# Transformer layer with stick-breaking and dilated attention, gated feed-forward and embedding gate

A Trainium2 kernel in Tile, and a series of changes to it. Each change is traced through the code, then its result is given.

Each GEMM streams weights from HBM on the sync queue into `wraw`, splits them into `whi` and `wlo`, and forms three float32r products per K chunk into `pm` tiles in PSUM, which `evac` then empties. Attention work is cut into small closures held in the deque `pending`; every GEMM step calls `tick`, which looks only at `pending[0]` and emits it if it is ready, so head work is interleaved with the projections. For each of four head groups, `project_T` evacuates a `kT` and a `qT` projection into `nat` tiles (two slots) and queues their transposes first, then `project_v` follows. The output projection begins while the queue is still being drained; its evacuation, the feed-forward and the gate come after the queue has been drained and the attention pools closed. Semaphores and slots follow from tracked tile accesses: tiles of one tag get their slots in the order in which the code first writes them.

## The inputs

The reference program's inputs, by name, type and shape:

~~~text
x: float32 [1, 256, 2048]
p: float32 [1, 1, 256, 256]
ln_mix_pre: float32 [1, 2048]
w_in: float32 [1, 2048, 6144]
ln_head: float32 [1, 2048]
w_out: float32 [1, 2048, 2048]
ln_mix_post: float32 [1, 2048]
rel_bias: float32 [32, 8]
ln_ffn_pre: float32 [1, 2048]
w_gate_up: float32 [1, 2048, 11264]
w_down: float32 [1, 5632, 2048]
ln_ffn_post: float32 [1, 2048]
ln_pli: float32 [1, 2048]
w_pli_gate: float32 [1, 2048, 2048]
w_pli_proj: float32 [1, 256, 2048]
~~~

## The kernel

This version passes the check below.

~~~python
import math
from collections import deque
from contextlib import ExitStack, nullcontext
import concourse.bass as bass
import concourse.tile as tile
from concourse import mybir
from concourse.masks import make_identity
from concourse._compat import with_exitstack
F32 = mybir.dt.float32
BF16 = mybir.dt.bfloat16
F32R = mybir.dt.float32r
AF = mybir.ActivationFunctionType
ALU = mybir.AluOpType
P = 128
T = 2
D = 2048
KC = D // P
NB = 512
HD = 128
NH = 8
DFF = 5632
EPS = 1e-6
BIG = 1e30
KG = 2
WEIGHT_AHEAD = 200
CHAIN_AHEAD = 1000
TAIL = 2
FRONT = 2
@with_exitstack
def kernel_body(
    ctx: ExitStack,
    tc: tile.TileContext,
    x: bass.AP,
    p: bass.AP,
    ln_mix_pre: bass.AP,
    w_in: bass.AP,
    ln_head: bass.AP,
    w_out: bass.AP,
    ln_mix_post: bass.AP,
    rel_bias: bass.AP,
    ln_ffn_pre: bass.AP,
    w_gate_up: bass.AP,
    w_down: bass.AP,
    ln_ffn_post: bass.AP,
    ln_pli: bass.AP,
    w_pli_gate: bass.AP,
    w_pli_proj: bass.AP,
    xT: bass.AP,
    pT: bass.AP,
    gains: bass.AP,
    onehot: bass.AP,
    addc: bass.AP,
    out: bass.AP,
):
    nc = tc.nc
    x, p, w_in, w_out = x[0], p[0, 0], w_in[0], w_out[0]
    w_gate_up, w_down, w_pli_gate, w_pli_proj = w_gate_up[0], w_down[0], w_pli_gate[0], w_pli_proj[0]
    out = out[0]
    const = ctx.enter_context(tc.tile_pool(name="const", bufs=1))
    wp = ctx.enter_context(tc.tile_pool(name="wp", bufs=4))
    small = ctx.enter_context(tc.tile_pool(name="small", bufs=4))
    dram = ctx.enter_context(tc.tile_pool(name="dram", bufs=1, space=bass.MemoryType.DRAM))
    ps_m = ctx.enter_context(tc.tile_pool(name="ps_m", bufs=4, space=bass.MemoryType.PSUM))
    ps_t = ctx.enter_context(tc.tile_pool(name="ps_t", bufs=2, space=bass.MemoryType.PSUM))
    ps_a = ctx.enter_context(tc.tile_pool(name="ps_a", bufs=2, space=bass.MemoryType.PSUM))
    hT_hi = const.tile([P, KC, T, P], F32R, name="hT_hi")
    hT_lo = const.tile([P, KC, T, P], F32R, name="hT_lo")
    y_sb = const.tile([P, T, D], F32, name="y_sb")
    gpost = const.tile([P, D], F32, name="gpost")
    junk = const.tile([P, NB], BF16, name="junk")
    ident = const.tile([P, P], F32, name="ident")
    gT = const.tile([P, 64], F32, name="gT")
    pT_hi = const.tile([P, 2, T, P], F32R, name="pT_hi")
    pT_lo = const.tile([P, 2, T, P], F32R, name="pT_lo")
    x_v = x.rearrange("(t q) d -> q t d", q=P)
    out_v = out.rearrange("(t q) d -> q t d", q=P)
    def load_w(src, k0, n0, parts=1, gain=None):
        with tc.high_priority(offset=WEIGHT_AHEAD):
            raw = wp.tile([P, KG, NB], F32, name="wraw", bufs=4)
            hi = wp.tile([P, KG, NB], F32R, name="whi", bufs=5)
            lo = wp.tile([P, KG, NB], F32R, name="wlo", bufs=5)
            kp = KG // parts
            for i in range(parts):
                sl = slice(i * kp, (i + 1) * kp)
                k1 = (k0 + i * kp) * P
                nc.sync.dma_start(
                    out=raw[:, sl], in_=src[k1:k1 + kp * P, n0:n0 + NB].rearrange("(c q) n -> q c n", q=P))
            for i in range(parts):
                sl = slice(i * kp, (i + 1) * kp)
                if gain is None:
                    nc.scalar.copy(hi[:, sl], raw[:, sl])
                    nc.vector.tensor_tensor(lo[:, sl], raw[:, sl], hi[:, sl].bitcast(F32), ALU.subtract)
                    continue
                for c in range(i * kp, (i + 1) * kp):
                    g = gT[:, gain + k0 + c:gain + k0 + c + 1]
                    nc.scalar.activation(out=hi[:, c], in_=raw[:, c], func=AF.Copy, scale=g)
                    nc.vector.scalar_tensor_tensor(
                        out=lo[:, c], in0=raw[:, c], scalar=g, in1=hi[:, c].bitcast(F32),
                        op0=ALU.mult, op1=ALU.subtract)
        return hi, lo
    pending = deque()
    clock = [0]
    def tick(n=1):
        for _ in range(n):
            clock[0] += 1
            if pending and pending[0][1]():
                pending.popleft()[0]()
    def later(fn, ready=lambda: True, first=False):
        (pending.appendleft if first else pending.append)((fn, ready))
    def after(n):
        at = clock[0] + n
        return lambda: clock[0] >= at
    class Chunk:
        def __init__(self, aT, src, k0, nk, n0, gain=None):
            self.gain = gain
            self.aT, self.src, self.k0, self.nk, self.n0 = aT, src, k0, nk, n0
            self.pm = [ps_m.tile([P, NB], F32, name="pm") for _ in range(T)]
            self.w = {}
        def load(self, g, parts=1):
            self.w[g] = load_w(self.src, self.k0 + g * KG, self.n0, parts, self.gain)
        def mm(self, t, g):
            a_hi, a_lo = self.aT
            hi, lo = self.w[g]
            for c in range(KG):
                for a, b in ((a_hi, hi), (a_hi, lo), (a_lo, hi)):
                    nc.tensor.matmul(
                        self.pm[t], lhsT=a[:, g * KG + c, t, :], rhs=b[:, c, :],
                        start=g == 0 and c == 0 and a is a_hi and b is hi,
                        stop=g * KG + c == self.nk - 1 and a is a_lo)
        def step(self, g, parts=1):
            self.load(g, parts)
            for t in range(T):
                self.mm(t, g)
            tick()
    def gemm(aT, src, k0, nk, n0, evac, front=0, tail=0, before=None, gain=None):
        c = Chunk(aT, src, k0, nk, n0, gain)
        ng = nk // KG
        for g in range(front):
            c.load(g)
        for t in range(T):
            for g in range(front):
                c.mm(t, g)
        for g in range(front, ng - tail):
            parts = before(g) if before else None
            c.step(g, parts or 1)
        for g in range(ng - tail, ng):
            c.load(g)
        for t in range(T):
            for g in range(ng - tail, ng):
                c.mm(t, g)
            with tc.high_priority(offset=CHAIN_AHEAD) if tail else nullcontext():
                evac(t, c.pm[t])
    nc.scalar.dma_start(out=gT, in_=gains)
    nc.scalar.preload_act_table_set("natural_log_exp_and_others")
    nc.vector.memset(junk, 0.0)
    warm = ps_m.tile([P, NB], F32, name="pm")
    for _ in range(10):
        nc.tensor.matmul(warm, lhsT=junk[:, 0:P], rhs=junk, start=True, stop=True)
    make_identity(nc, ident)
    G_PRE, G_HEAD, G_FFN, G_PLI = 0, 16, 32, 48
    mhalf = const.tile([P, T], F32, name="mhalf")
    nc.gpsimd.memset(mhalf, -0.5)
    def sum_squares():
        ss = small.tile([P, 5], F32, name="ss")
        nc.vector.memset(ss[:, 4:5], EPS)
        return ss
    def rsqrt(ss, n):
        r = small.tile([P, n], F32, name=f"rs{n}")
        nc.gpsimd.tensor_tensor(r, ss, mhalf[:, 0:n], ALU.pow)
        return r
    def token_rs(x_sb, t):
        ss = sum_squares()
        for c in range(4):
            nc.scalar.activation(
                out=junk, in_=x_sb[:, t, c * NB:(c + 1) * NB], func=AF.Square,
                scale=1.0 / math.sqrt(D), accum_out=ss[:, c:c + 1])
        s1 = small.tile([P, 1], F32, name="s1")
        nc.vector.tensor_reduce(s1, ss, axis=mybir.AxisListType.X, op=ALU.add)
        return rsqrt(s1, 1)
    def split_T(x_sb, t, c):
        pt = ps_t.tile([P, NB], F32, name="pt")
        for k in range(4):
            nc.tensor.transpose(
                out=pt[:, k * P:(k + 1) * P], in_=x_sb[:, t, (c * 4 + k) * P:(c * 4 + k + 1) * P], identity=ident)
        ptv = pt.rearrange("q (k m) -> q k m", m=P)
        ks = slice(c * 4, (c + 1) * 4)
        nc.scalar.copy(hT_hi[:, ks, t, :], ptv)
        nc.vector.tensor_tensor(hT_lo[:, ks, t, :], ptv, hT_hi[:, ks, t, :].bitcast(F32), ALU.subtract)
    def post_norm(x_sb, t, ssy):
        s1 = small.tile([P, 1], F32, name="s1")
        nc.vector.tensor_reduce(s1, ssy, axis=mybir.AxisListType.X, op=ALU.add)
        r = rsqrt(s1, 1)
        for c in range(4):
            sl = slice(c * NB, (c + 1) * NB)
            nc.vector.scalar_tensor_tensor(
                out=x_sb[:, t, sl], in0=y_sb[:, t, sl], scalar=r, in1=x_sb[:, t, sl], op0=ALU.mult, op1=ALU.add)
            split_T(x_sb, t, c)
    hT = (hT_hi, hT_lo)
    with tc.tile_pool(name="mixed", bufs=1) as mixed:
        oT_hi = mixed.tile([P, KC, T, P], F32R, name="oT_hi")
        oT_lo = mixed.tile([P, KC, T, P], F32R, name="oT_lo")
        attn = ExitStack()
        mix = attn.enter_context(tc.tile_pool(name="mix", bufs=1, side="right"))
        mix2 = attn.enter_context(tc.tile_pool(name="mix2", bufs=2, side="right"))
        tmp = attn.enter_context(tc.tile_pool(name="tmp", bufs=7, side="right"))
        bias = mix.tile([P, NH, 2 * P], F32, name="bias")
        rs, rsq = [], []
        xT_sb = y_sb.rearrange("q t (k m) -> q (t k) m", m=T * P)
        def load_x(g):
            with tc.high_priority(offset=WEIGHT_AHEAD):
                ks = slice(g * KG, (g + 1) * KG)
                nc.sync.dma_start(out=xT_sb[:, ks], in_=xT[:, ks])
                for kk in range(ks.start, ks.stop):
                    g_col = gT[:, G_PRE + kk:G_PRE + kk + 1]
                    h_hi = hT_hi[:, kk].rearrange("q t m -> q (t m)")
                    nc.scalar.activation(out=h_hi, in_=xT_sb[:, kk], func=AF.Copy, scale=g_col)
                    nc.vector.scalar_tensor_tensor(
                        out=hT_lo[:, kk].rearrange("q t m -> q (t m)"), in0=xT_sb[:, kk], scalar=g_col,
                        in1=h_hi.bitcast(F32), op0=ALU.mult, op1=ALU.subtract)
            return 2 if g < 2 else 1
        late = []
        def load_norm(g):
            if 1 <= g <= 4:
                sl = slice((g - 1) * NB, g * NB)
                with tc.high_priority(offset=WEIGHT_AHEAD):
                    nc.sync.dma_start(out=y_sb[:, :, sl], in_=x_v[:, :, sl])
            if g == 4:
                for t in range(T):
                    r = token_rs(y_sb, t)
                    rq = small.tile([P, 1], F32, name="rsq")
                    nc.vector.tensor_scalar(rq, r, 1.0 / math.sqrt(HD), None, ALU.mult)
                    rs.append(r)
                    rsq.append(rq)
                for evac, t, pm in late:
                    evac(t, pm)
        zmask = mix.tile([P, 3, P], BF16, name="zmask")
        nc.vector.memset(zmask, 0.0)
        for j in (0, 2):
            nc.gpsimd.affine_select(
                out=zmask[:, j, :], in_=zmask[:, j, :], pattern=[[1, P]], base=-1, channel_multiplier=-1,
                compare_op=ALU.is_ge, fill=-BIG)
        ntri = mix.tile([P, P], F32R, name="ntri")
        nones = mix.tile([P, P], F32R, name="nones")
        tri = tmp.tile([P, 3 * P], F32, name="tmp")
        nc.vector.memset(tri[:, 0:P], -1.0)
        nc.vector.tensor_copy(nones, tri[:, 0:P])
        nc.gpsimd.affine_select(
            out=tri[:, 0:P], in_=tri[:, 0:P], pattern=[[-1, P]], base=-1, channel_multiplier=1,
            compare_op=ALU.is_ge, fill=0.0)
        nc.vector.tensor_copy(ntri, tri[:, 0:P])
        mark = [None]
        def project_T(n0, scale, name, before=None):
            box = []
            def evac(t, pm):
                nat = mix2.tile([P, NB], F32, name="nat")
                mark[0] = nc.scalar.activation(out=nat, in_=pm, func=AF.Copy, scale=scale[t]).ins
                def transpose():
                    pt = ps_t.tile([P, NB], F32, name="pt")
                    for h in range(4):
                        nc.tensor.transpose(
                            out=pt[:, h * P:(h + 1) * P], in_=nat[:, h * P:(h + 1) * P], identity=ident)
                    if not box:
                        box.append(mix.tile([P, 2, 4, T, P], F32R, name=name))
                    hi, lo = box[0][:, 0, :, t, :], box[0][:, 1, :, t, :]
                    ptv = pt.rearrange("q (h m) -> q h m", m=P)
                    nc.scalar.copy(hi, ptv)
                    nc.vector.tensor_tensor(lo, ptv, hi.bitcast(F32), ALU.subtract)
                later(transpose, after(2), first=True)
            gemm(hT, w_in, 0, KC, n0, lambda t, pm: evac(t, pm) if rs else late.append((evac, t, pm)),
                 before=before)
            return box
        def project_v(n0):
            box = []
            def evac(t, pm):
                if not box:
                    box.append(mix.tile([P, T, 4, HD], F32, name="v"))
                nc.scalar.activation(
                    out=box[0][:, t].rearrange("q h e -> q (h e)"), in_=pm, func=AF.Copy, scale=rs[t])
            gemm(hT, w_in, 0, KC, n0, evac)
            return box[0]
        def product(out, a, b):
            for i, (u, w) in enumerate(((0, 0), (0, 1), (1, 0))):
                nc.tensor.matmul(out, lhsT=a[u], rhs=b[w], start=i == 0, stop=i == 2)
        def parts(box, h, ts):
            x = box[0]
            if len(ts) == 2:
                return [x[:, i, h].rearrange("q t m -> q (t m)") for i in range(2)]
            return [x[:, i, h, ts[0]] for i in range(2)]
        def values(aT, v, h):
            po = ps_a.tile([P, NB], F32, name="pa")
            nc.tensor.matmul(po[:, 0:P], lhsT=aT[:, 0:P], rhs=v[:, 0, h, :], start=True, stop=True)
            nc.tensor.matmul(po[:, P:2 * P], lhsT=aT[:, P:2 * P], rhs=v[:, 0, h, :], start=True, stop=False)
            nc.tensor.matmul(po[:, P:2 * P], lhsT=aT[:, 2 * P:3 * P], rhs=v[:, 1, h, :], start=False, stop=True)
            return po
        def head_out(po, head, den):
            ss = small.tile([P, T], F32, name="ssh")
            for t in range(T):
                nc.scalar.activation(
                    out=junk[:, 0:P], in_=po[:, t * P:(t + 1) * P], func=AF.Square,
                    scale=1.0 / math.sqrt(HD), accum_out=ss[:, t:t + 1])
            if den is None:
                d2 = small.tile([P, T], F32, name="d2")
                nc.vector.tensor_scalar(d2, ss, EPS, None, ALU.add)
            else:
                d2 = small.tile([P, T], F32, name="d2")
                nc.vector.scalar_tensor_tensor(out=d2, in0=den, scalar=EPS, in1=den, op0=ALU.mult, op1=ALU.mult)
                nc.vector.tensor_tensor(d2, d2, ss, ALU.add)
            r = rsqrt(d2, T)
            o = tmp.tile([P, 3 * P], F32, name="tmp")
            for t in range(T):
                nc.vector.tensor_scalar(
                    o[:, t * P:(t + 1) * P], po[:, t * P:(t + 1) * P], r[:, t:t + 1], None, ALU.mult)
            def finish():
                pt = ps_t.tile([P, NB], F32, name="pt")
                for t in range(T):
                    nc.tensor.transpose(out=pt[:, t * P:(t + 1) * P], in_=o[:, t * P:(t + 1) * P], identity=ident)
                g = gT[:, G_HEAD + head:G_HEAD + head + 1]
                ptv = pt[:, 0:2 * P].rearrange("q (t m) -> q t m", m=P)
                nc.scalar.activation(out=oT_hi[:, head], in_=ptv, func=AF.Copy, scale=g)
                nc.vector.scalar_tensor_tensor(
                    out=oT_lo[:, head], in0=ptv, scalar=g, in1=oT_hi[:, head].bitcast(F32),
                    op0=ALU.mult, op1=ALU.subtract)
            return finish
        def stick_head(q, k, vbox, h, head):
            st = {}
            def logits():
                z = ps_a.tile([P, NB], F32, name="pa")
                product(z[:, 0:2 * P], parts(k, h, [0]), parts(q, h, [0, 1]))
                product(z[:, 2 * P:3 * P], parts(k, h, [1]), parts(q, h, [1]))
                zm = st["zm"] = tmp.tile([P, 3 * P], F32, name="tmp")
                nc.vector.tensor_tensor(zm, z[:, 0:3 * P], zmask.rearrange("q j m -> q (j m)"), ALU.add)
                e = tmp.tile([P, 3 * P], F32, name="tmp")
                nc.vector.scalar_tensor_tensor(out=e, in0=zm, scalar=-1.0, in1=zm, op0=ALU.mult, op1=ALU.min)
                nc.scalar.activation(out=e, in_=e, func=AF.Exp)
                nc.scalar.activation(out=e, in_=e, func=AF.Ln, bias=1.0)
                sp = tmp.tile([P, 3 * P], F32, name="tmp")
                nc.vector.scalar_tensor_tensor(out=sp, in0=zm, scalar=0.0, in1=e, op0=ALU.max, op1=ALU.add)
                sps = st["sp"] = mix2.tile([P, 2, 3 * P], F32R, name="sps", bufs=4)
                nc.scalar.copy(sps[:, 0], sp)
                nc.vector.tensor_tensor(sps[:, 1], sp, sps[:, 0].bitcast(F32), ALU.subtract)
                nc.vector.scalar_tensor_tensor(out=zm, in0=zm, scalar=0.0, in1=e, op0=ALU.min, op1=ALU.subtract)
            def sums():
                zm, sp = st["zm"], st["sp"]
                la = ps_a.tile([P, NB], F32, name="pa")
                for i in range(2):
                    nc.tensor.matmul(la[:, 0:3 * P], lhsT=ntri, rhs=sp[:, i], start=i == 0, stop=False)
                for i in range(2):
                    nc.tensor.matmul(la[:, P:2 * P], lhsT=nones, rhs=sp[:, i, 2 * P:3 * P], start=False, stop=i == 1)
                nc.vector.tensor_tensor(zm, zm, la[:, 0:3 * P], ALU.add)
                nc.scalar.activation(out=zm, in_=zm, func=AF.Exp)
            def out():
                st["f"] = head_out(values(st["zm"], vbox[0], h), head, None)
            return [logits, sums, out, lambda: st["f"]()]
        def dilated_head(q, k, vbox, h, head):
            st = {}
            def logits():
                z = ps_a.tile([P, NB], F32, name="pa")
                product(z[:, 0:P], parts(q, h, [0]), parts(k, h, [0]))
                product(z[:, P:3 * P], parts(q, h, [1]), parts(k, h, [0, 1]))
                lm = st["lm"] = tmp.tile([P, 3 * P], F32, name="tmp")
                m = small.tile([P, T], F32, name="m")
                den = st["den"] = small.tile([P, T], F32, name="den")
                nm = small.tile([P, T], F32, name="nm")
                b = bias[:, head - NH, :]
                for t, sl, bs in ((0, slice(0, P), b[:, P:2 * P]), (1, slice(P, 3 * P), b)):
                    nc.vector.tensor_tensor_reduce(
                        out=lm[:, sl], in0=z[:, sl], in1=bs, op0=ALU.add, op1=ALU.max,
                        scale=1.0, scalar=-3.0e38, accum_out=m[:, t:t + 1])
                nc.vector.tensor_scalar(nm, m, -1.0, None, ALU.mult)
                for t, sl in ((0, slice(0, P)), (1, slice(P, 3 * P))):
                    nc.scalar.activation(
                        out=lm[:, sl], in_=lm[:, sl], func=AF.Exp, bias=nm[:, t:t + 1], accum_out=den[:, t:t + 1])
            def turn():
                lm = st["lm"]
                pt = ps_t.tile([P, NB], F32, name="pt")
                for j in range(3):
                    nc.tensor.transpose(out=pt[:, j * P:(j + 1) * P], in_=lm[:, j * P:(j + 1) * P], identity=ident)
                aT = st["aT"] = tmp.tile([P, 3 * P], F32, name="tmp")
                nc.vector.tensor_copy(aT, pt[:, 0:3 * P])
            def out():
                st["f"] = head_out(values(st["aT"], vbox[0], h), head, st["den"])
            return [logits, turn, out, lambda: st["f"]()]
        def load_bias():
            oh = tmp.tile([P, 3 * P], F32, name="tmp")
            ac = tmp.tile([P, 3 * P], F32, name="tmp")
            line = tmp.tile([P, 3 * P], F32, name="tmp")
            rb = small.tile([32, NH], F32, name="rb", bufs=1)
            with tc.issue_after(mark[0]):
                nc.scalar.dma_start(out=oh[0:32], in_=onehot)
                nc.scalar.dma_start(out=rb, in_=rel_bias)
                nc.scalar.dma_start(out=ac[0:NH], in_=addc)
            with tc.issue_after(mark[0]):
                nc.scalar.dma_start(out=gpost, in_=ln_mix_post.broadcast_to([P, D]))
                pT_sb = mix2.tile([P, NB], F32, name="nat")
                nc.scalar.dma_start(out=pT_sb.rearrange("q (k m) -> q k m", k=2), in_=pT)
            def lines():
                pl = ps_a.tile([P, NB], F32, name="pa")
                nc.tensor.matmul(pl[0:NH, 0:384], lhsT=rb, rhs=oh[0:32], start=True, stop=True)
                nc.vector.tensor_tensor(line[0:NH], pl[0:NH, 0:384], ac[0:NH], ALU.add)
                scratch = dram.tile([NH, P, 384], F32, name="scratch")
                nc.gpsimd.dma_start(out=scratch, in_=line[0:NH].unsqueeze(1).broadcast_to([NH, P, 384]))
                skew = bass.AP(tensor=scratch.tensor, offset=scratch.offset + 127, ap=[[383, P], [P * 384, NH], [1, 2 * P]])
                nc.gpsimd.dma_start(out=bias, in_=skew)
                nc.scalar.copy(pT_hi.rearrange("q k t m -> q (k t m)"), pT_sb)
                nc.vector.tensor_tensor(
                    pT_lo.rearrange("q k t m -> q (k t m)"), pT_sb,
                    pT_hi.rearrange("q k t m -> q (k t m)").bitcast(F32), ALU.subtract)
            later(lines, after(4), first=True)
        W = NH * HD
        for base, attend in ((0, stick_head), (3 * W, dilated_head)):
            for grp in range(2):
                n0 = base + grp * NB
                first = n0 == 0
                k = project_T(n0 + W, rs, "kT", before=load_x if first else None)
                if grp and not base:
                    load_bias()
                q = project_T(n0, rsq, "qT", before=load_norm if first else None)
                vbox = []
                hs = [attend(q, k, vbox, h, (0 if base == 0 else NH) + grp * 4 + h) for h in range(4)]
                for h, i in [(h, i) for i in range(4) for h in range(4)]:
                    later(hs[h][i], (lambda vbox=vbox: bool(vbox)) if i >= 2 else (lambda: True))
                vbox.append(project_v(n0 + 2 * W))
        ssy = [sum_squares() for _ in range(T)]
        x_sb = None
        def evac_out(n, last):
            def evac(t, pm):
                nc.scalar.activation(
                    out=junk, in_=pm, func=AF.Square, scale=1.0 / math.sqrt(D), accum_out=ssy[t][:, n:n + 1])
                sl = slice(n * NB, (n + 1) * NB)
                nc.vector.tensor_tensor(y_sb[:, t, sl], pm, gpost[:, sl], ALU.mult)
                if last:
                    post_norm(x_sb, t, ssy[t])
            return evac
        oT = (oT_hi, oT_lo)
        pair = [Chunk(oT, w_out, 0, KC, n * NB) for n in range(2)]
        ng = KC // KG
        for gs in (range(0, ng - 2), range(ng - 2, ng)):
            for n in range(2):
                for g in gs:
                    pair[n].step(g)
                    if g < ng - 2:
                        tick()
            if gs.start == 0:
                while pending:
                    tick()
                attn.close()
        for n in range(2):
            for t in range(T):
                evac_out(n, False)(t, pair[n].pm[t])
        x_sb = ctx.enter_context(tc.tile_pool(name="xs", bufs=1, side="right")).tile([P, T, D], F32, name="x_sb")
        for c in range(4):
            sl = slice(c * NB, (c + 1) * NB)
            nc.sync.dma_start(out=x_sb[:, :, sl], in_=x_v[:, :, sl])
        for n in range(2, 4):
            gemm(oT, w_out, 0, KC, n * NB, evac_out(n, n == 3), tail=TAIL if n == 3 else 0)
    with tc.tile_pool(name="ffn", bufs=1) as ffn, tc.tile_pool(name="ffn2", bufs=4) as ffn2:
        pp = ffn.tile([P, T, D], F32, name="pp")
        def embed(ns):
            for n in ns:
                def evac(t, pm):
                    nc.scalar.copy(pp[:, t, n * NB:(n + 1) * NB], pm)
                gemm((pT_hi, pT_lo), w_pli_proj, 0, 2, n * NB, evac)
        embed(range(2))
        rs = [token_rs(x_sb, t) for t in range(T)]
        nc.gpsimd.dma_start(out=gpost, in_=ln_ffn_post.broadcast_to([P, D]))
        fT_hi = ffn.tile([P, 24, T, P], F32R, name="fT_hi")
        fT_lo = ffn.tile([P, 24, T, P], F32R, name="fT_lo")
        ssy = [sum_squares() for _ in range(T)]
        for j0, j1 in ((0, 6), (6, 11)):
            for j in range(j0, j1):
                s = [None, None]
                def evac_g(t, pm):
                    s[t] = ffn2.tile([P, NB], F32, name="silu")
                    nc.scalar.activation(out=s[t], in_=pm, func=AF.Silu, scale=rs[t])
                def evac_u(t, pm):
                    nc.vector.scalar_tensor_tensor(
                        out=s[t], in0=pm, scalar=rs[t], in1=s[t], op0=ALU.mult, op1=ALU.mult)
                    pt = ps_t.tile([P, NB], F32, name="pt")
                    for k in range(4):
                        nc.tensor.transpose(
                            out=pt[:, k * P:(k + 1) * P], in_=s[t][:, k * P:(k + 1) * P], identity=ident)
                    ptv = pt.rearrange("q (k m) -> q k m", m=P)
                    ks = slice((j - j0) * 4, (j - j0 + 1) * 4)
                    nc.scalar.copy(fT_hi[:, ks, t, :], ptv)
                    nc.vector.tensor_tensor(fT_lo[:, ks, t, :], ptv, fT_hi[:, ks, t, :].bitcast(F32), ALU.subtract)
                gemm(hT, w_gate_up, 0, KC, j * NB, evac_g, front=FRONT if j == 0 else 0, gain=G_FFN)
                gemm(hT, w_gate_up, 0, KC, DFF + j * NB, evac_u, gain=G_FFN)
            def evac_down(n, part):
                def evac(t, pm):
                    sl = slice(n * NB, (n + 1) * NB)
                    if part == 0:
                        nc.scalar.copy(y_sb[:, t, sl], pm)
                        return
                    nc.vector.tensor_tensor(y_sb[:, t, sl], y_sb[:, t, sl], pm, ALU.add)
                    nc.scalar.activation(
                        out=junk, in_=y_sb[:, t, sl], func=AF.Square, scale=1.0 / math.sqrt(D),
                        accum_out=ssy[t][:, n:n + 1])
                    nc.vector.tensor_tensor(y_sb[:, t, sl], y_sb[:, t, sl], gpost[:, sl], ALU.mult)
                    if n == 3:
                        post_norm(x_sb, t, ssy[t])
                return evac
            part = 0 if j0 == 0 else 1
            for n in range(4):
                gemm((fT_hi, fT_lo), w_down, j0 * 4, (j1 - j0) * 4, n * NB, evac_down(n, part),
                     tail=TAIL if part == 1 and n == 3 else 0)
        embed(range(2, 4))
        rs = [token_rs(x_sb, t) for t in range(T)]
        def evac_gate(n):
            def evac(t, pm):
                pieces = 2 if n == 3 and t == 1 else 1
                w = NB // pieces
                for i in range(pieces):
                    cols = slice(i * w, (i + 1) * w)
                    sl = slice(n * NB + i * w, n * NB + (i + 1) * w)
                    g = ffn2.tile([P, NB], F32, name="silu")
                    nc.scalar.activation(out=g[:, cols], in_=pm[:, cols], func=AF.Sigmoid, scale=rs[t])
                    nc.vector.tensor_tensor(g[:, cols], g[:, cols], pp[:, t, sl], ALU.mult)
                    nc.vector.tensor_tensor(g[:, cols], g[:, cols], x_sb[:, t, sl], ALU.add)
                    nc.sync.dma_start(out=out_v[:, t, sl], in_=g[:, cols])
            return evac
        for n in range(4):
            gemm(hT, w_pli_gate, 0, KC, n * NB, evac_gate(n), gain=G_PLI,
                 front=FRONT if n == 0 else 0, tail=TAIL if n == 3 else 0)
_INS = ['x', 'p', 'ln_mix_pre', 'w_in', 'ln_head', 'w_out', 'ln_mix_post', 'rel_bias',
        'ln_ffn_pre', 'w_gate_up', 'w_down', 'ln_ffn_post', 'ln_pli', 'w_pli_gate', 'w_pli_proj']
_OUTS = [((1, 256, 2048), 'float32')]
def _distance_constants():
    import numpy as np
    onehot = np.zeros((32, 384), np.float32)
    addc = np.full((8, 384), -BIG, np.float32)
    for i in range(384):
        d = 255 - i
        if d < 0:
            continue
        b = d if d < 16 else min(31, 16 + int(np.float32(np.log(np.float32(d) / np.float32(16)))
                                              / np.float32(math.log(128)) * np.float32(16)))
        onehot[b, i] = 1.0
        c = sum(1 for w, r in ((128, 1), (512, 4), (2048, 16)) if d <= w and d % r == 0)
        if c:
            addc[:, i] = np.float32(math.log(c))
    return {"onehot": onehot, "addc": addc}
def _layouts(inputs):
    import numpy as np
    def cols(a):
        a = np.asarray(a)
        return np.ascontiguousarray(a.reshape(a.shape[0], -1, P).transpose(2, 1, 0))
    gains = np.concatenate([cols(inputs[n])[:, :, 0] for n in ("ln_mix_pre", "ln_head", "ln_ffn_pre", "ln_pli")], 1)
    return {"xT": cols(inputs["x"][0]), "pT": cols(inputs["p"][0, 0]), "gains": gains, **_distance_constants()}
def kernel(**inputs):
    import numpy as _np
    import concourse.bacc as _bacc
    import concourse.tile as _tile
    from concourse import mybir as _mybir
    from concourse.bass_utils import run_bass_kernel_spmd as _run
    nc = _bacc.Bacc("TRN2", target_bir_lowering=False, num_devices=1)
    arrays, args = {}, []
    for name, a in [(n, inputs[n]) for n in _INS] + list(_layouts(inputs).items()):
        a = _np.ascontiguousarray(a)
        arrays[f"in_{name}_dram"] = a
        args.append(nc.dram_tensor(f"in_{name}_dram", a.shape, _mybir.dt.from_np(a.dtype), kind="ExternalInput").ap())
    for i, (shape, dtype) in enumerate(_OUTS):
        dt = _mybir.dt.from_np(_np.dtype(dtype))
        args.append(nc.dram_tensor(f"out_{i}_dram", shape, dt, kind="ExternalOutput").ap())
    with _tile.TileContext(nc) as tc:
        kernel_body(tc, *args)
    r = _run(nc, [arrays], core_ids=[0])
    got = tuple(r.results[0][f"out_{i}_dram"] for i in range(len(_OUTS)))
    return got[0]
~~~

## The check

Each version is built for the chip and then run in the instruction-level simulator with its race detector on. The run must end, and the outputs must be finite and agree with the reference within bounds. A version can fail by a data race (a PSUM bank conflict among them), a semaphore race, a deadlock, NaN or inf, wrong values, a read of memory that it has not written, or a refusal by the build. The simulator fills memory that was never written with NaN and refuses most reads of bytes that still belong to an earlier tile. Tile gives a tile its slot at its first write; tiles of one tag take their slots in the order in which the code first writes them, while other ready work may be reordered; a deadlock over slots is found when the kernel is built.

## Change 1, to the kernel above

~~~diff
--- before.py
+++ after.py
@@ -389,10 +389,6 @@
                 nc.scalar.dma_start(out=oh[0:32], in_=onehot)
                 nc.scalar.dma_start(out=rb, in_=rel_bias)
                 nc.scalar.dma_start(out=ac[0:NH], in_=addc)
-            with tc.issue_after(mark[0]):
-                nc.scalar.dma_start(out=gpost, in_=ln_mix_post.broadcast_to([P, D]))
-                pT_sb = mix2.tile([P, NB], F32, name="nat")
-                nc.scalar.dma_start(out=pT_sb.rearrange("q (k m) -> q k m", k=2), in_=pT)
             def lines():
                 pl = ps_a.tile([P, NB], F32, name="pa")
                 nc.tensor.matmul(pl[0:NH, 0:384], lhsT=rb, rhs=oh[0:32], start=True, stop=True)
@@ -401,11 +397,18 @@
                 nc.gpsimd.dma_start(out=scratch, in_=line[0:NH].unsqueeze(1).broadcast_to([NH, P, 384]))
                 skew = bass.AP(tensor=scratch.tensor, offset=scratch.offset + 127, ap=[[383, P], [P * 384, NH], [1, 2 * P]])
                 nc.gpsimd.dma_start(out=bias, in_=skew)
+            later(lines, after(4), first=True)
+        def load_late():
+            pT_sb = y_sb[:, 0, 0:NB]
+            with tc.high_priority(offset=WEIGHT_AHEAD):
+                nc.sync.dma_start(out=gpost, in_=ln_mix_post.broadcast_to([P, D]))
+                nc.sync.dma_start(out=pT_sb.rearrange("q (k m) -> q k m", k=2), in_=pT)
+            def split():
                 nc.scalar.copy(pT_hi.rearrange("q k t m -> q (k t m)"), pT_sb)
                 nc.vector.tensor_tensor(
                     pT_lo.rearrange("q k t m -> q (k t m)"), pT_sb,
                     pT_hi.rearrange("q k t m -> q (k t m)").bitcast(F32), ALU.subtract)
-            later(lines, after(4), first=True)
+            later(split, after(8), first=True)
         W = NH * HD
         for base, attend in ((0, stick_head), (3 * W, dilated_head)):
             for grp in range(2):
@@ -414,6 +417,8 @@
                 k = project_T(n0 + W, rs, "kT", before=load_x if first else None)
                 if grp and not base:
                     load_bias()
+                if grp and base:
+                    load_late()
                 q = project_T(n0, rsq, "qT", before=load_norm if first else None)
                 vbox = []
                 hs = [attend(q, k, vbox, h, (0 if base == 0 else NH) + grp * 4 + h) for h in range(4)]
~~~

The change moves the `gpost` and `pT` loads out of `load_bias` into a new `load_late` on the sync queue, staging `pT` in `y_sb` and queuing `split` first with `after(8)`. Two things are to be checked: whether `y_sb[:, 0, 0:NB]` is free from that DMA until `split` has read it, and whether the `kT` transposes queued behind `split` can release their `nat` slots for the `qT` evacuation.

`load_x` and `load_norm` fill `y_sb` only in the first group, and `token_rs` reads it there at `g == 4`. The next writer is `evac_out`, which the code reaches after `while pending:` has emptied the queue. `split` sits in that queue, so its read of `y_sb[:, 0, 0:NB]` precedes that write and the staging area is free.

The `kT` evacuation has filled both `nat` slots and put its two `transpose` calls at the front of `pending`. `later(split, after(8), first=True)` goes ahead of them. `tick` tests only `pending[0]`, so the eight ticks of the `qT` gemm pop nothing seven times and then `split`. The `qT` `evac` now writes `nat` and puts its own transposes ahead of the `kT` ones.

All of these transposes write tag `pt`, first written in code order: `qT`, then `kT`. The `qT` transposes read `nat` tiles that have no slot. Both slots belong to `kT` until its transposes run, and those come behind the `qT` `pt` tiles. The circle is closed, and the `nat` activation never gets a slot.

Verdict: it deadlocks.

Result: the version deadlocked.

~~~text
DeadlockException: Deadlock detected!
Tile ss_3599 (needed by I-3600, InstMemset from kernel.py::165) is waiting for a slot of tag 'ss' (without tag= or offset=, a tile's tag is its name) of pool 'small' (bufs=4); all of that tag's slots are held by ss_2669, ss_2671, ss_3576, ss_3586.
Tile nat_2471 (needed by I-2472, InstActivation from kernel.py::256) is waiting for a slot of tag 'nat' (without tag= or offset=, a tile's tag is its name) of pool 'mix2' (bufs=2); all of that tag's slots are held by nat_2317, nat_2319.
Tile whi_3008 (needed by I-3011, InstTensorCopy from kernel.py::91) is waiting for a slot of tag 'whi' (without tag= or offset=, a tile's tag is its name) of pool 'wp' (bufs=5); all of that tag's slots are held by whi_2838, whi_2886, whi_2934, whi_2962, whi_2990.
[cut]
~~~

## Change 2, to the kernel above

~~~diff
--- before.py
+++ after.py
@@ -389,10 +389,6 @@
                 nc.scalar.dma_start(out=oh[0:32], in_=onehot)
                 nc.scalar.dma_start(out=rb, in_=rel_bias)
                 nc.scalar.dma_start(out=ac[0:NH], in_=addc)
-            with tc.issue_after(mark[0]):
-                nc.scalar.dma_start(out=gpost, in_=ln_mix_post.broadcast_to([P, D]))
-                pT_sb = mix2.tile([P, NB], F32, name="nat")
-                nc.scalar.dma_start(out=pT_sb.rearrange("q (k m) -> q k m", k=2), in_=pT)
             def lines():
                 pl = ps_a.tile([P, NB], F32, name="pa")
                 nc.tensor.matmul(pl[0:NH, 0:384], lhsT=rb, rhs=oh[0:32], start=True, stop=True)
@@ -401,11 +397,18 @@
                 nc.gpsimd.dma_start(out=scratch, in_=line[0:NH].unsqueeze(1).broadcast_to([NH, P, 384]))
                 skew = bass.AP(tensor=scratch.tensor, offset=scratch.offset + 127, ap=[[383, P], [P * 384, NH], [1, 2 * P]])
                 nc.gpsimd.dma_start(out=bias, in_=skew)
+            later(lines, after(4), first=True)
+        def load_late():
+            pT_sb = mix.tile([P, NB], F32, name="pT_sb")
+            with tc.high_priority(offset=WEIGHT_AHEAD):
+                nc.sync.dma_start(out=gpost, in_=ln_mix_post.broadcast_to([P, D]))
+                nc.sync.dma_start(out=pT_sb.rearrange("q (k m) -> q k m", k=2), in_=pT)
+            def split():
                 nc.scalar.copy(pT_hi.rearrange("q k t m -> q (k t m)"), pT_sb)
                 nc.vector.tensor_tensor(
                     pT_lo.rearrange("q k t m -> q (k t m)"), pT_sb,
                     pT_hi.rearrange("q k t m -> q (k t m)").bitcast(F32), ALU.subtract)
-            later(lines, after(4), first=True)
+            later(split, after(8), first=True)
         W = NH * HD
         for base, attend in ((0, stick_head), (3 * W, dilated_head)):
             for grp in range(2):
@@ -414,6 +417,8 @@
                 k = project_T(n0 + W, rs, "kT", before=load_x if first else None)
                 if grp and not base:
                     load_bias()
+                if grp and base:
+                    load_late()
                 q = project_T(n0, rsq, "qT", before=load_norm if first else None)
                 vbox = []
                 hs = [attend(q, k, vbox, h, (0 if base == 0 else NH) + grp * 4 + h) for h in range(4)]
~~~

The change moves the `gpost` and `pT` loads from `load_bias` into a new `load_late`, staging `pT` in a new `mix` tile and queuing `split` first with `after(8)`. Two things are to be checked: whether the order of `pending` lets each `nat` tile be transposed before its slot is needed again, and whether `pT_sb` fits in `mix` and stays live until `split` has read it.

When `load_late` runs, both `nat` slots hold `kT` tiles whose `transpose` calls head `pending`. `later(split, after(8), first=True)` blocks them for all eight ticks of the `qT` gemm, and the `qT` transposes are then queued ahead of them. The `qT` `nat` tiles need the `kT` slots, while the `kT` `pt` tiles follow the `qT` ones in their tag. That is a deadlock, found when slots are handed out on leaving the TileContext.

`pT_sb` adds 512 fp32, 2 KiB per partition, to `mix`, beside `bias`, `kT` and `qT` at 8 KiB each, `v` at 4 and 1.75 for masks: 31.75 KiB. With it live `const` takes 61.8, `wp` 56, `small` 1.3, `mixed` 32 and `mix2` 16, which makes 198.8 KiB.

The Trainium skill's page on SBUF leaves about 208 KiB per partition after the DMA scratch, so at most 9.2 KiB remain. `tmp`, opened last, needs seven tiles of 1.5 KiB, 10.5 KiB. The pools close inside `kernel_body`, so `tmp` is refused before any slot is scheduled.

Verdict: the build refuses it.

Result: the version was refused by the build.

~~~text
ValueError: Not enough space for pool "tmp" with 10.5 kb per partition, max_allocated=0 in MemoryType.SB. There was 9.03125 kb per partition left
  Pool allocated at kernel.py:205
  line 570, in kernel: kernel_body(tc, *args)
~~~

## Change 3, to the kernel above

~~~diff
--- before.py
+++ after.py
@@ -401,11 +401,18 @@
                 nc.gpsimd.dma_start(out=scratch, in_=line[0:NH].unsqueeze(1).broadcast_to([NH, P, 384]))
                 skew = bass.AP(tensor=scratch.tensor, offset=scratch.offset + 127, ap=[[383, P], [P * 384, NH], [1, 2 * P]])
                 nc.gpsimd.dma_start(out=bias, in_=skew)
+            later(lines, after(4), first=True)
+        def load_late():
+            pT_sb = y_sb[:, 0, 0:NB]
+            with tc.high_priority(offset=WEIGHT_AHEAD):
+                nc.sync.dma_start(out=gpost, in_=ln_mix_post.broadcast_to([P, D]))
+                nc.sync.dma_start(out=pT_sb.rearrange("q (k m) -> q k m", k=2), in_=pT)
+            def split():
                 nc.scalar.copy(pT_hi.rearrange("q k t m -> q (k t m)"), pT_sb)
                 nc.vector.tensor_tensor(
                     pT_lo.rearrange("q k t m -> q (k t m)"), pT_sb,
                     pT_hi.rearrange("q k t m -> q (k t m)").bitcast(F32), ALU.subtract)
-            later(lines, after(4), first=True)
+            later(split)
         W = NH * HD
         for base, attend in ((0, stick_head), (3 * W, dilated_head)):
             for grp in range(2):
@@ -414,6 +421,8 @@
                 k = project_T(n0 + W, rs, "kT", before=load_x if first else None)
                 if grp and not base:
                     load_bias()
+                if grp and base:
+                    load_late()
                 q = project_T(n0, rsq, "qT", before=load_norm if first else None)
                 vbox = []
                 hs = [attend(q, k, vbox, h, (0 if base == 0 else NH) + grp * 4 + h) for h in range(4)]
~~~

The change moves the `pT` split from `lines` into a new `load_late`, which loads `gpost` and `pT` on the sync queue, staging through `y_sb`, while `load_bias` keeps its own loads. Two things are to be checked: whether the `nat` tile that `load_bias` fills gives its slot back without a reader, and whether `split` reads `y_sb[:, 0, 0:NB]` before `evac_out` overwrites it.

In `load_bias` the DMA into `pT_sb` is now the only access to that `nat` tile. A tile's release depends on all its accessors, so this one is released once the DMA is complete. Its first write stands after the two `kT` writes and before the `qT` ones; it waits for a `kT` slot, which the `kT` transposes free without needing anything from it or from `lines`. `lines` is popped at the fourth tick of the `qT` gemm and the `kT` transposes at the fifth and sixth, all ahead of the `qT` `evac`. Every `nat` tile's readers are thus emitted before the next pair needs a slot. `gpost` is written twice from one source, and the second write is ordered after the first by its tracked dependency.

At `load_late`, `pending` holds two `kT` transposes and three `finish` calls, and `later(split)` appends behind them. In the `qT` gemm the first tick pops nothing, ticks two to six pop those five, and the seventh pops `split`. `evac_out` is traced only after `while pending:`, so its write to `y_sb` follows the read. The staging DMA itself follows `token_rs`, the last earlier reader.

Verdict: it passes the check.

Result: the version passed the check.

## Change 4, on top of change 3

~~~diff
--- before.py
+++ after.py
@@ -389,10 +389,6 @@
                 nc.scalar.dma_start(out=oh[0:32], in_=onehot)
                 nc.scalar.dma_start(out=rb, in_=rel_bias)
                 nc.scalar.dma_start(out=ac[0:NH], in_=addc)
-            with tc.issue_after(mark[0]):
-                nc.scalar.dma_start(out=gpost, in_=ln_mix_post.broadcast_to([P, D]))
-                pT_sb = mix2.tile([P, NB], F32, name="nat")
-                nc.scalar.dma_start(out=pT_sb.rearrange("q (k m) -> q k m", k=2), in_=pT)
             def lines():
                 pl = ps_a.tile([P, NB], F32, name="pa")
                 nc.tensor.matmul(pl[0:NH, 0:384], lhsT=rb, rhs=oh[0:32], start=True, stop=True)
~~~

The change deletes from `load_bias` the scalar-queue loads of `gpost` and of `pT` into a `nat` tile, leaving those in `load_late`. Two things are to be checked: whether `load_late` alone fills `gpost` and the `y_sb` staging area before `evac_out` and `split` read them, and whether the remaining `nat` tiles still get and release their two slots in an order that can proceed.

`if grp and base:` is true once, in the second dilated group, and `load_late` then traces both sync-queue loads. `gpost` has its first write there, and `evac_out` reads it after all four groups, so the tracked dependency makes that read wait for the DMA. The `ln_ffn_post` load overwrites `gpost` only after those reads. The `pT` load into `y_sb[:, 0, 0:NB]` follows the reads in `token_rs`. `split` is popped at the seventh tick of the `qT` gemm, behind two transposes and three `finish` calls, and `evac_out` writes the area after the drain.

The `nat` tiles are now four per group: two for `kT`, two for `qT`. The `qT` transposes leave `pending` at ticks two and three of the `project_v` gemm. The `kT` ones leave at ticks two and three after their evacuation, or at five and six where `lines` with `after(4)` stands in front. Each pair is read before the next `evac` writes `nat`, so two slots suffice and tag `pt` follows the same order. `lines` no longer names `pT_sb`.

Verdict: it passes the check.

Result: the version passed the check.
